# A change to a kernel

A Trainium2 kernel in raw Bass. Each change is traced through the code before it is run; then its result is given, and at the end why.

## The inputs

From the reference program:

~~~python
D_MODEL = 1024
BATCH = 1
SEQ = 256
DEPTH = 1
CHUNK = 64
N_META = 16
Q_BLOCK = 128
ROPE_THETA = 10000.0
NORM_EPS = 1e-6
NEG_INF = -1e30
FOX_HEADS = 8
FOX_HEAD_DIM = 64
DSA_HEADS = 8
Q_RANK = 256
KV_RANK = 128
QK_NOPE_DIM = 64
QK_ROPE_DIM = 32
V_HEAD_DIM = 64
IDX_HEADS = 4
IDX_HEAD_DIM = 64
IDX_ROPE_DIM = 32
IDX_TOPK_MAX = 256
N_EXPERTS = 32
TOP_K = 4
D_EXPERT = D_MODEL
SWIGLU_ALPHA = 1.702
SWIGLU_LIMIT = 7.0
EXPERT_BLOCK = 128
FOX_WIDTH = FOX_HEADS * FOX_HEAD_DIM
DSA_WIDTH = DSA_HEADS * V_HEAD_DIM
IN_SPLITS = (FOX_WIDTH, FOX_WIDTH, FOX_WIDTH, FOX_HEADS, Q_RANK, KV_RANK, QK_ROPE_DIM, IDX_HEAD_DIM, IDX_HEADS, D_MODEL, D_MODEL)
D_IN = sum(IN_SPLITS)
kernel_name = 'hybrid_fox_dsa_moe_meta_layer'
_drawn_inputs = setup_inputs
def setup_inputs(seed: int = 0) -> dict:
    key = jax.random.key(seed)
    ks = jax.random.split(key, 24)
    f32 = jnp.float32
    L = DEPTH
    def nrm(k, shape, scale):
        return jax.random.normal(k, shape, f32) * scale
    def gain(k, shape):
        return 1.0 + 0.02 * jax.random.normal(k, shape, f32)
    return {
        'x': nrm(ks[0], (BATCH, SEQ, D_MODEL), 1.0),
        'meta_tokens': nrm(ks[1], (N_META, D_MODEL), 1.0),
        'norm_mix_g': gain(ks[2], (L, D_MODEL)),
        'w_in': nrm(ks[3], (L, D_MODEL, D_IN), D_MODEL ** -0.5),
        'b_forget': nrm(ks[4], (L, FOX_HEADS), 0.1),
        'q_norm_g': gain(ks[5], (L, Q_RANK)),
        'w_uq': nrm(ks[6], (L, Q_RANK, DSA_HEADS * (QK_NOPE_DIM + QK_ROPE_DIM)), Q_RANK ** -0.5),
        'kv_norm_g': gain(ks[7], (L, KV_RANK)),
        'w_uk': nrm(ks[8], (L, DSA_HEADS, QK_NOPE_DIM, KV_RANK), KV_RANK ** -0.5),
        'w_uv': nrm(ks[9], (L, DSA_HEADS, KV_RANK, V_HEAD_DIM), KV_RANK ** -0.5),
        'w_qidx': nrm(ks[10], (L, Q_RANK, IDX_HEADS * IDX_HEAD_DIM), Q_RANK ** -0.5),
        'kidx_ln_g': gain(ks[11], (L, IDX_HEAD_DIM)),
        'kidx_ln_b': nrm(ks[12], (L, IDX_HEAD_DIM), 0.02),
        'w_branch_a': nrm(ks[13], (L, FOX_WIDTH, D_MODEL), FOX_WIDTH ** -0.5),
        'w_branch_b': nrm(ks[14], (L, DSA_WIDTH, D_MODEL), DSA_WIDTH ** -0.5),
        'w_out': nrm(ks[15], (L, D_MODEL, D_MODEL), D_MODEL ** -0.5),
        'norm_ffn_g': gain(ks[16], (L, D_MODEL)),
        'w_router': nrm(ks[17], (L, D_MODEL, N_EXPERTS), D_MODEL ** -0.5),
        'b_router': nrm(ks[18], (L, N_EXPERTS), 0.01),
        'w_gate_up': nrm(ks[19], (L, N_EXPERTS, D_MODEL, 2 * D_EXPERT), D_MODEL ** -0.5),
        'b_gate_up': nrm(ks[20], (L, N_EXPERTS, 2 * D_EXPERT), 0.01),
        'w_down': nrm(ks[21], (L, N_EXPERTS, D_EXPERT, D_MODEL), D_EXPERT ** -0.5),
        'b_down': nrm(ks[22], (L, N_EXPERTS, D_MODEL), 0.01),
        'norm_final_g': gain(ks[23], (D_MODEL,)),
    }
def setup_inputs(seed=0):
    import zlib
    import numpy as np
    out = dict(_drawn_inputs(seed))
    spreads = {}
    factors = {'kv_norm_g': 3.241, 'b_gate_up': 8.0, 'b_down': 8.0, 'norm_final_g': 2.904}
    for name, (base, spread) in spreads.items():
        noise = np.random.default_rng([zlib.crc32(name.encode()), seed]).standard_normal(out[name].shape)
        drawn = base * np.exp(spread * noise) if base else spread * noise
        out[name] = jnp.asarray(drawn.astype(out[name].dtype))
    for name, factor in factors.items():
        out[name] = (out[name] * factor).astype(out[name].dtype)
    return out
~~~

## The kernel

This version passes the check below. Parts that the changes do not touch are left out, as marked.

~~~python
import concourse.bass as bass
from concourse import mybir
from contextlib import ExitStack
P = 128
D = 1024
SEQ = 256
META = 16
KEYS = META + SEQ
CH = D // P
HEADS = 8
HD = 64
NOPE, ROPE = 64, 32
QK = NOPE + ROPE
QRANK, KVRANK = 256, 128
IH, ID = 4, 64
TOPK_SEL = 64
EXPERTS, TOPK = 32, 4
ARENA = 31800
CAP = 64
PAIRS = EXPERTS // 2
RCOLS = EXPERTS + 2
EPS = 1e-6
# ... lines 23 to 26 left out
MID = 8 + QRANK + KVRANK + ROPE + ID + IH
# ... lines 28 to 31 left out
TILES = [(P, META), (P, META + P), (META, 0)]
WIDTH = [META + P, META + 2 * P]
K_ID, K_LT, K_ONE, K_FM, K_CM, K_IOTA, K_COS, K_SIN = 0, 128, 256, 384, 656, 928, 992, 1040
# ... lines 35 to 44 stand in the diff
V_MIX, V_FFN, V_Q, V_KV, V_ROWS = 0, 8, 16, 18, 19
def mixer_jobs():
    jobs = ["vec"]
# ... lines 48 to 50 left out
    jobs += [("ka", k) for k in range(4)]
    jobs += [("cqT", 0), ("ckvT", 0)]
    jobs += [("qa", k) for k in range(4)]
# ... lines 54 to 62 stand in the diff
    for i in range(len(items) + 2):
        if i < len(items):
            jobs.append(("S", i))
# ... lines 66 to 77 left out
def build(nc, x, meta, w_in, b_forget, w_uq, w_uk, w_uv, w_qidx, kln_g, kln_b, w_a, w_b, w_out,
# ... lines 79 to 86 left out
    with ctx:
# ... lines 88 to 92 left out
        kst = sb("kst", KCOLS)
        h1 = sb("h1", 2 * D)
# ... lines 95 to 102 left out
        st = sb("st", 64)
# ... lines 104 to 110 left out
        at = [0]
        def take(n):
            at[0] += n
# ... lines 114 to 141 stand in the diff
        vb = take(3 * 512).rearrange("p (t n) -> p t n", t=3)
        kaT = take(4 * KEYS).rearrange("p (c k) -> p c k", c=4)
# ... lines 144 to 149 stand in the diff
        wq = gaS.rearrange("p (c n) -> p c n", c=2)
        qtok = gbS.rearrange("p (t n) -> p t n", t=2)
# ... lines 152 to 156 left out
        isc = isc.rearrange("p (t k) -> p t k", t=2)
        wrk = wrk.rearrange("p (t k) -> p t k", t=2)
        selb = selb.rearrange("p (t k) -> p t k", t=2)
        pr = pr.rearrange("p (t k) -> p t k", t=3)
        sm = sm.rearrange("p (t k) -> p t k", t=3)
# ... lines 162 to 168 stand in the diff
        xg = take(CH * P).rearrange("p (c j) -> p c j", c=CH)
        gl = take(2 * D).rearrange("p (e n) -> p e n", e=2)
        glu = take(2 * 512).rearrange("p (e n) -> p e n", e=2)
        lin = take(2 * 512).rearrange("p (e n) -> p e n", e=2)
        sg = take(2 * 512).rearrange("p (e n) -> p e n", e=2)
        act = take(2 * 512).rearrange("p (e n) -> p e n", e=2)
        yr = take(D)
        pick = take(2 * P).rearrange("p (t j) -> p t j", t=2)
        pickg = take(2 * P).rearrange("p (t j) -> p t j", t=2)
        pickgT = take(2 * P)
# ... lines 179 to 186 stand in the diff
        fmask = kst[:, K_FM:K_FM + KEYS]
        cmask = kst[:, K_CM:K_CM + KEYS]
# ... lines 189 to 191 left out
        psum = ctx.enter_context(nc.psum_tensor("psum", [P, 8 * 512], f32))
        bank = [psum[:, n * 512:(n + 1) * 512] for n in range(8)]
        def banks(a, b):
            return psum[:, a * 512:b * 512]
        s_x = sem("x_loaded")
        s_vec = sem("vectors_loaded")
        s_idn = sem("identity_loaded")
# ... lines 199 to 203 left out
        slot_loaded = [sem(f"slot{n}_loaded") for n in range(ESLOT)]
        slot_used = [sem(f"slot{n}_used") for n in range(ESLOT)]
# ... lines 206 to 208 left out
        s_ss = sem("x_squares_summed")
        s_ms = sem("x_mean_square_ready")
        s_sd = sem("x_deviation_ready")
        s_xs = sem("x_scaled")
# ... lines 213 to 229 left out
        s_mg = sem("merged_ready")
# ... lines 231 to 242 left out
        s_gl = sem("gate_up_rows_in_sbuf")
        s_tf = sem("gate_up_transposed")
        s_pick0 = sem("first_pick_ready")
        s_pick = sem("gated_pick_ready")
        s_gath = sem("pair_gathered")
        s_xg = sem("gathered_in_sbuf")
        s_pgf = sem("gated_pick_transposed")
        s_pgt = sem("gated_pick_in_sbuf")
        s_glu = sem("glu_clamped")
        s_sig = sem("sigmoid_ready")
        s_act = sem("activation_ready")
        s_y = sem("down_rows_in_sbuf")
        s_sc = sem("rows_scattered")
        s_acc = sem("rows_added")
        s_fss = sem("final_squares_summed")
        s_fms = sem("final_mean_square_ready")
        s_fsd = sem("final_deviation_ready")
# ... lines 260 to 263 left out
        s_moe = sem("vector_expert_step")
        block = ctx.enter_context(nc.Block())
        def job_bank(name):
            return bank[JOB[name] % ROT]
        def fill_begin(pe, name):
            n = JOB[name]
            if n >= ROT:
                pe.wait_ge(emptied[n % ROT], n // ROT)
        def fill_end(last, name):
            last.then_inc(filled[JOB[name] % ROT], 1)
        def wait_filled(eng, name):
            eng.wait_ge(filled[JOB[name] % ROT], JOB[name] // ROT + 1)
        def empty_end(last, name):
# ... lines 277 to 291 stand in the diff
            if n >= NSLOT:
                wait_filled(sp, LAST_READ[n - NSLOT])
            sp.dma_start(dst, src).then_inc(slot_loaded[n % NSLOT], 16)
# ... lines 295 to 301 left out
        def _(sp):
# ... lines 303 to 308 stand in the diff
                in_cols(sp, 2 + k, C_KA + 256 * k, 256)
# ... lines 310 to 317 left out
            for k in range(2):
                in_rows(sp, 16 + k, w_a, 256 * k)
            for k in range(2):
# ... lines 321 to 361 stand in the diff
            sp.wait_ge(s_out, 32)
        @block.gpsimd
        def _(pool):
            nc.gpsimd.memset(st[:], 1.0).then_inc(s_clear, 1)
            nc.gpsimd.memset(mid[:, 2, :], 0.0).then_inc(s_clear, 1)
            pool.dma_start(braw, b_gu[0]).then_inc(s_bias, 16)
            pool.dma_start(kst[:, P:KCOLS], consts[:, P:KCOLS]).then_inc(s_kst, 16)
            for dst, src in ((bfor, b_forget), (klng, kln_g), (klnb, kln_b), (brt, b_router)):
                pool.dma_start(dst[:], src.broadcast_to([P, dst.shape[1]])).then_inc(s_late, 16)
# ... lines 371 to 379 left out
        def _(sc):
            row = [0]
            def vec(dram, rows):
# ... lines 383 to 389 stand in the diff
            vec(kv_norm_g, 1)
            sc.wait_ge(s_clear, 1)
# ... lines 392 to 401 stand in the diff
            def strips_out(name, dst, width):
# ... lines 403 to 415 left out
            sc.activation(e, e, ACT.Exp, scale=-1.0).then_inc(s_ach, 1)
            sc.wait_ge(s_ach, 2)
            sc.activation(e, e, ACT.Ln, bias=1.0).then_inc(s_fl, 1)
# ... lines 419 to 429 left out
            sc.activation(st[:, 8:16], st[:, 8:16], ACT.Sqrt).then_inc(s_msd, 1)
# ... lines 431 to 438 left out
            for k in range(4):
                name = ("kc", k)
                wait_filled(sc, name)
# ... lines 442 to 447 stand in the diff
            for n in range(2 * IH):
                t, h = divmod(n, IH)
# ... lines 450 to 452 left out
                wait_filled(sc, name)
# ... lines 454 to 461 stand in the diff
                    copy_out(("qT", t, n), qcat[0:QK, 4 * n:4 * n + 4, t * P:(t + 1) * P],
# ... lines 463 to 466 left out
            def output_tile(n):
                sc.wait_ge(s_pv, 4 * n + 4)
                dst = (oaT if n < 2 else obT)[:, :, (n % 2) * P:(n % 2 + 1) * P]
                sc.activation(dst, bank[6 + n % 2].rearrange("p (c k) -> p c k", c=4), ACT.Copy).then_inc(s_on, 1)
            for i, (b, t, h) in enumerate(ITEMS):
# ... lines 472 to 478 left out
                if i % 2 == 1:
                    name = ("gate", i // 2)
                    dst = (gaS if i < 16 else gbS)[:, i // 2 % CH, :]
# ... lines 482 to 486 left out
            sc.activation(st[:, 60:61], st[:, 61:62], ACT.Sqrt)
# ... lines 488 to 494 stand in the diff
            sc.dma_start(bdn, b_dn[0]).then_inc(s_bdn, 16)
            sc.dma_start(gfin, norm_final_g.rearrange("(a n) -> a n", a=1).broadcast_to([P, D])).then_inc(s_gfin, 16)
            for t in range(2):
                sc.wait_ge(s_rmx, t + 1)
                sc.activation(rk[:, 64 + 32 * t:96 + 32 * t], rk[:, 32 * t:32 * t + 32], ACT.Exp,
                              bias=st[:, 24 + t:25 + t]).then_inc(s_rex, 1)
            sc.wait_ge(s_np, 1)
            n_pass = sc.value_load(npi[0:1, 0:1], min_val=1, max_val=SEQ // CAP)
# ... lines 503 to 525 stand in the diff
            chain = [0]
            def link(ins):
                chain[0] += 1
                ins.then_inc(s_dch, 1)
                dve.wait_ge(s_dch, chain[0])
            def scaled(dst, src, vec, cols):
                return v.tensor_tensor(dst, src, vec.unsqueeze(2).broadcast_to([P] + cols), ALU.mult)
            def rope4(dst1, dst2, x1, x2, c, s, tmp):
# ... lines 534 to 539 left out
                return v.tensor_tensor(dst2, c_, d_, ALU.add)
            dve.wait_ge(s_x, 48)
# ... lines 542 to 557 stand in the diff
                    wait_filled(dve, name)
                    cs = 4 if t < 2 else CH
                    src = job_bank(name)[:, 0:cs * rows].rearrange("p (c k) -> p c k", c=cs)
                    empty_end(scaled(xnT[:, 4 * n:4 * n + cs, col:col + rows], src,
                                     vT[:, V_MIX + 4 * n:V_MIX + 4 * n + cs], [cs, rows]), name)
            wait_filled(dve, "bias")
            empty_end(v.tensor_copy(biasT[:], job_bank("bias")), "bias")
            dve.wait_ge(s_late, 80)
            for t in range(3):
                wait_emptied(dve, ("mid", t))
            z = logf[:, 0, :].rearrange("p (t h) -> p t h", t=3)
            v.tensor_tensor(z, mid[:, :, M_F:M_F + HEADS], bfor[:].unsqueeze(1).broadcast_to([P, 3, HEADS]),
                            ALU.add).then_inc(s_fz, 1)
# ... lines 571 to 608 left out
            empty_end(v.tensor_scalar(ckvT, job_bank(("ckvT", 0))[:, 0:KEYS], vT[:, V_KV:V_KV + 1], None,
                                      ALU.mult), ("ckvT", 0))
# ... lines 611 to 687 left out
            for m in range(4):
# ... lines 689 to 697 left out
                v.tensor_tensor(a, a, b_, ALU.add).then_inc(s_mg, 1)
            rk3 = rank[:].rearrange("p (t e) -> p t e", t=2)
            gt3 = gates[:].rearrange("p (t e) -> p t e", t=2)
            def pick_pair(col):
                for t in range(2):
                    ins = v.tensor_tensor(pick[:, t, :].rearrange("p (e j) -> p e j", e=2),
                                          iota.unsqueeze(1).broadcast_to([P, 2, CAP]),
                                          rk3[:, t, col].unsqueeze(2).broadcast_to([P, 2, CAP]), ALU.is_equal)
                return ins
            def gate_pair(col):
                for t in range(2):
                    ins = v.tensor_tensor(pickg[:, t, :].rearrange("p (e j) -> p e j", e=2),
                                          pick[:, t, :].rearrange("p (e j) -> p e j", e=2),
                                          gt3[:, t, col].unsqueeze(2).broadcast_to([P, 2, CAP]), ALU.mult)
                return ins
# ... lines 713 to 720 stand in the diff
            msk = rk[:, 192:256]
            def add_projected(t, n):
                name = ("out", t, n)
                wait_filled(dve, name)
                dst = h1[:, t * D + 512 * n:t * D + 512 * (n + 1)]
                empty_end(v.tensor_tensor(dst, dst, job_bank(name), ALU.add), name)
            def features_out(t, n):
                name = ("hT", t, n)
                wait_filled(dve, name)
                src = job_bank(name).rearrange("p (c k) -> p c k", c=4)
                empty_end(scaled(hT[:, 4 * n:4 * n + 4, t * P:(t + 1) * P], src,
                                 vT[:, V_FFN + 4 * n:V_FFN + 4 * n + 4], [4, P]), name)
            def row_scale(t):
                dve.wait_ge(s_hss, t + 1)
                v.tensor_scalar(st[:, 22 + t:23 + t], st[:, 20 + t:21 + t], 1.0 / D, EPS, ALU.mult,
                                ALU.add).then_inc(s_hms, 1)
# ... lines 737 to 790 left out
            gate_pair(slice(0, 2)).then_inc(s_pick, 1)
# ... lines 792 to 794 left out
            n_pass = dve.value_load(npi[0:1, 0:1], min_val=1, max_val=SEQ // CAP)
# ... lines 796 to 846 stand in the diff
        def _(pe):
            mm = nc.tensor.matmul
            tr = nc.tensor.transpose
# ... lines 850 to 856 stand in the diff
            pe.wait_ge(s_vec, 64)
            fill_end(tr(job_bank("vec")[:, 0:V_ROWS], vraw[0:V_ROWS, :], ident[0:V_ROWS, 0:V_ROWS]), "vec")
            for t, (rows, col) in enumerate(TILES):
                pe.wait_ge(s_xs, t + 1)
# ... lines 861 to 898 left out
            meta_strips(("mid", 2), q, lambda j, c: win(j // 2, half)[:, c, (j % 2) * q:(j % 2 + 1) * q])
# ... lines 900 to 950 left out
            wait_emptied(pe, ("cqT", 0))
# ... lines 952 to 959 left out
            wait_emptied(pe, ("ckvT", 0))
            wait_emptied(pe, "ukT")
            for k in range(4):
                name = ("kc", k)
# ... lines 964 to 969 stand in the diff
                fill_begin(pe, name)
                for h in range(IH):
# ... lines 972 to 975 left out
            for t in range(2):
                wait_emptied(pe, ("qiT", t))
                for h in range(IH):
                    name = ("dots", t, h)
# ... lines 980 to 994 stand in the diff
                    name = ("qT", t, n)
                    fill_begin(pe, name)
# ... lines 997 to 1070 left out
            for b, (kind, src, s0) in enumerate((("ba", oaT, 16), ("bb", obT, 18))):
# ... lines 1072 to 1074 left out
                for m in range(4):
                    name = (kind, m)
                    fill_begin(pe, name)
                    for k in range(2):
                        for c in range(4):
                            w = slot(s0 + c // 2).rearrange("p (k n) -> p k n", k=2)[:, c % 2, :]
                            ins = mm(job_bank(name)[:, k * SEQ:(k + 1) * SEQ],
# ... lines 1082 to 1094 stand in the diff
                fill_end(ins, name)
            def residual_features(t, n):
# ... lines 1097 to 1133 left out
            def gather():
                for c in range(CH):
                    for t in range(2):
                        ins = mm(bank[c // 4][:, (c % 4) * P:(c % 4 + 1) * P],
                                 hs[:, t, c * P:(c + 1) * P], pick[:, t, :], start=t == 0, stop=t == 1)
                ins.then_inc(s_gath, 1)
# ... lines 1140 to 1154 left out
            for t in range(2):
# ... lines 1156 to 1222 stand in the diff
def _constants(np):
# ... lines 1224 to 1231 left out
    half = ROPE // 2
    inv = (np.float32(10000.0) ** (-np.arange(half, dtype=np.float32) / np.float32(half))).astype(np.float32)
    for t, (rows, col) in enumerate(TILES):
# ... lines 1235 to 1238 left out
def kernel(**inputs):
# ... lines 1240 to 1245 left out
    for name in _INS:
        a = _np.ascontiguousarray(inputs[name])
        arrays[f"in_{name}"] = a
        aps[name] = nc.dram_tensor(f"in_{name}", a.shape, _mybir.dt.from_np(a.dtype), kind="ExternalInput").ap()
    consts = _constants(_np)
    arrays["consts"] = consts
    aps["consts"] = nc.dram_tensor("consts", consts.shape, _mybir.dt.float32, kind="ExternalInput").ap()
# ... lines 1253 to 1260 left out
~~~

## The check

Each version is built for the chip and then run in the instruction-level simulator with its race detector on. The run must end, and the outputs must be finite and agree with the reference within bounds. A version can fail by a data race, a semaphore race, a deadlock, NaN or inf, wrong values, a read of memory that it has not written, or a refusal by the build. The simulator fills memory that was never written with NaN and refuses most reads of bytes that still belong to an earlier tile.

## Change 1, to the kernel above

~~~diff
--- before.py
+++ after.py
@@ -35,10 +35,12 @@
 KCOLS = 1088
 SLOT = 2048
 NSLOT = 8
-ESLOT = 12
+ESLOT = 16
 MIX_LOADS = 24
 PAIR_LOADS = 24
-USES = PAIR_LOADS // ESLOT
+UNROLL = 2
+TURNS = PAIRS // UNROLL
+USES = UNROLL * PAIR_LOADS // ESLOT
 LAST_READ = [("mid", 2)] * 2 + [("ka", 1), ("ka", 3), ("qa", 1), ("qa", 3)] + [("va", 2)] * 2 \
     + [("gate", 2 * m + 1) for m in range(8)] + [("ba", 3)] * 2 + [("bb", 3)] * 2 \
     + [("out", 1, 1)] * 4
@@ -54,9 +56,10 @@
     jobs += [("kkT", 0), "FT"]
     jobs += [("q", t, n) for t in range(2) for n in range(2)]
     jobs += [("kc", k) for k in range(4)]
+    jobs += [("va", 0)]
     jobs += [("qiT", t) for t in range(2)]
     jobs += [("dots", t, h) for t in range(2) for h in range(IH)]
-    jobs += [("va", t) for t in range(3)]
+    jobs += [("va", 1), ("va", 2)]
     jobs += [("qT", t, n) for t in range(2) for n in range(2)]
     jobs += [("vb", t) for t in range(3)]
     items = attention_items()
@@ -114,28 +117,22 @@
             assert at[0] <= ARENA, at[0]
             return arena[:, at[0] - n:at[0]]
         xs = take(3 * D)
-        xnT = take(CH * KEYS).rearrange("p (c k) -> p c k", c=CH)
         qaT = take(4 * SEQ).rearrange("p (c k) -> p c k", c=4)
+        mid = take(3 * MID).rearrange("p (t n) -> p t n", t=3)
+        qiT = take(IH * SEQ).rearrange("p (h k) -> p h k", h=IH)
+        wuv = take(512)
+        wuk = take(512)
+        cqT = take(2 * SEQ).rearrange("p (c k) -> p c k", c=2)
+        ckvT = take(KEYS)
+        kk = take(3 * 96).rearrange("p (t n) -> p t n", t=3)
+        sq = take(3 * 96)
+        logf = take(4 * 24)
         gaS = take(CH * SEQ)
         gbS = take(CH * SEQ)
         oaT = take(4 * SEQ).rearrange("p (c k) -> p c k", c=4)
         obT = take(4 * SEQ).rearrange("p (c k) -> p c k", c=4)
-        mid = take(3 * MID).rearrange("p (t n) -> p t n", t=3)
-        qiT = take(IH * SEQ).rearrange("p (h k) -> p h k", h=IH)
-        kiT = take(KEYS)
-        wuv = take(512)
-        wuk = take(512)
-        ukT = take(512)
-        cqT = take(2 * SEQ).rearrange("p (c k) -> p c k", c=2)
-        ckvT = take(KEYS)
-        kk = take(3 * 96).rearrange("p (t n) -> p t n", t=3)
-        sq = take(3 * 96)
-        isc = take(2 * KEYS)
-        wrk = take(2 * KEYS)
-        selb = take(2 * KEYS)
-        sm = take(3 * KEYS)
-        logf = take(4 * 24)
-        tail = at[0]
+        at[0] = tail = 15 * D
+        xnT = take(CH * KEYS).rearrange("p (c k) -> p c k", c=CH)
         qcat = take(HEADS * SEQ)
         kcat = take(HEADS * KEYS)
         va = take(3 * 512).rearrange("p (t n) -> p t n", t=3)
@@ -144,6 +141,13 @@
         nF = take(KEYS)
         pT = take(4 * 384)
         pr = take(3 * KEYS)
+        sm = take(3 * KEYS)
+        selb = take(2 * KEYS)
+        isc = take(2 * KEYS)
+        wrk = take(2 * KEYS)
+        ukT = take(512)
+        kiT = take(KEYS)
+        assert at[0] - tail >= (ESLOT - NSLOT) * SLOT
         more = arena[:, tail:tail + (ESLOT - NSLOT) * SLOT]
         rel = oaT.rearrange("p c k -> p (c k)")[:, 0:3 * KEYS]
         braw = qcat[0:EXPERTS, :]
@@ -162,7 +166,6 @@
         rel = rel.rearrange("p (t k) -> p t k", t=3)
         pT = pT.rearrange("p (b t k) -> p b t k", b=4, t=3)
         logf = logf.rearrange("p (a n) -> p a n", a=4)
-        ARENA_USED = at[0]
         at[0] = 0
         hs = take(2 * D).rearrange("p (t n) -> p t n", t=2)
         hT = take(CH * SEQ).rearrange("p (c k) -> p c k", c=CH)
@@ -179,8 +182,8 @@
         gfin = take(D)
         bdn = take(D)[0:EXPERTS, :]
         gatesT = take(2 * P)[0:EXPERTS, :]
-        fin = take(2 * D).rearrange("p (t n) -> p t n", t=2)
-        assert at[0] <= tail and more.shape[1] == (ESLOT - NSLOT) * SLOT
+        fin = gl.rearrange("p e n -> p (e n)").rearrange("p (t n) -> p t n", t=2)
+        assert at[0] <= tail
         ident = kst[:, K_ID:K_ID + P]
         ltri = kst[:, K_LT:K_LT + P]
         ones = kst[:, K_ONE:K_ONE + P]
@@ -277,15 +280,18 @@
             last.then_inc(emptied[JOB[name] % ROT], 1)
         def wait_emptied(eng, name):
             eng.wait_ge(emptied[JOB[name] % ROT], JOB[name] // ROT + 1)
-        def gate_up_done(eng, g, e):
-            k = 8 * e + 7
-            eng.wait_ge(slot_used[k % ESLOT], g * USES + (k // ESLOT + 1))
-        def down_done(eng, g):
-            eng.wait_ge(slot_used[(PAIR_LOADS - 1) % ESLOT], g * USES + USES)
+        def gate_up_done(eng, turn, u, e):
+            k = PAIR_LOADS * u + 8 * e + 7
+            eng.wait_ge(slot_used[place(k)], turn * USES + (k // ESLOT + 1))
+        def down_done(eng, turn, u):
+            k = PAIR_LOADS * u + PAIR_LOADS - 1
+            eng.wait_ge(slot_used[place(k)], turn * USES + (k // ESLOT + 1))
         def slot(n):
             return ring[:, (n % NSLOT) * SLOT:(n % NSLOT + 1) * SLOT]
+        def place(k):
+            return (k + NSLOT) % ESLOT
         def eslot(k):
-            n = k % ESLOT
+            n = place(k)
             return ring[:, n * SLOT:(n + 1) * SLOT] if n < NSLOT else more[:, (n - NSLOT) * SLOT:(n - NSLOT + 1) * SLOT]
         w_in_v = w_in[0].rearrange("(c p) n -> p c n", p=P)
         def load(sp, n, dst, src):
@@ -303,6 +309,7 @@
             sp.dma_start(h1[:, 0:D], x[0, 0:P, :]).then_inc(s_x, 16)
             sp.dma_start(h1[:, D:2 * D], x[0, P:2 * P, :]).then_inc(s_x, 16)
             sp.dma_start(xs[0:META, 2 * D:3 * D], meta).then_inc(s_x, 16)
+            sp.dma_start(kst[:, 0:P], consts[:, 0:P]).then_inc(s_idn, 16)
             in_cols(sp, 0, C_MID, MID // 2)
             in_cols(sp, 1, C_MID + MID // 2, MID // 2)
             for k in range(2):
@@ -321,41 +328,42 @@
                 in_rows(sp, 18 + k, w_b, 256 * k)
             for k in range(4):
                 in_rows(sp, 20 + k, w_out, 256 * k)
-            def expert_load(i, k):
+            def expert_load(j, kk):
+                u, k = divmod(kk, PAIR_LOADS)
+                pair = j * (2 * UNROLL) + 2 * u
                 if k < 16:
-                    src = w_gu[0, bass.ds(i * 2 + k // 8, 1), (k % 8) * P:(k % 8 + 1) * P, :]
-                    sp.dma_start(eslot(k), src.rearrange("e p n -> p (e n)")).then_inc(slot_loaded[k % ESLOT], 16)
+                    src = w_gu[0, bass.ds(pair + k // 8, 1), (k % 8) * P:(k % 8 + 1) * P, :]
+                    sp.dma_start(eslot(kk), src.rearrange("e p n -> p (e n)")).then_inc(slot_loaded[place(kk)], 16)
                 else:
                     r = 2 * P * ((k - 16) // 2)
-                    src = w_dn[0, bass.ds(i * 2 + k % 2, 1), r:r + 2 * P, :]
-                    sp.dma_start(eslot(k).rearrange("p (k n) -> p k n", k=2),
-                                 src.rearrange("e (k p) n -> p (e k) n", p=P)).then_inc(slot_loaded[k % ESLOT], 16)
-            def rest_of_pair(g, i):
-                for k in range(ESLOT, PAIR_LOADS):
-                    sp.wait_ge(slot_used[k % ESLOT], g * USES + k // ESLOT)
-                    expert_load(i, k)
-            def whole_pass(g0):
-                with sp.Fori(0, PAIRS - 1) as i:
-                    rest_of_pair(g0 + i, i)
-                    for k in range(ESLOT):
-                        sp.wait_ge(slot_used[k], (g0 + i) * USES + USES)
-                        expert_load(i + 1, k)
-                rest_of_pair(g0 + (PAIRS - 1), PAIRS - 1)
+                    src = w_dn[0, bass.ds(pair + k % 2, 1), r:r + 2 * P, :]
+                    sp.dma_start(eslot(kk).rearrange("p (k n) -> p k n", k=2),
+                                 src.rearrange("e (k p) n -> p (e k) n", p=P)).then_inc(slot_loaded[place(kk)], 16)
+            def rest_of_turn(turn, j):
+                for kk in range(ESLOT, UNROLL * PAIR_LOADS):
+                    sp.wait_ge(slot_used[place(kk)], turn * USES + kk // ESLOT)
+                    expert_load(j, kk)
+            def whole_pass(turn0):
+                with sp.Fori(0, TURNS - 1) as j:
+                    rest_of_turn(turn0 + j, j)
+                    for kk in range(ESLOT):
+                        sp.wait_ge(slot_used[place(kk)], (turn0 + j) * USES + USES)
+                        expert_load(j + 1, kk)
+                rest_of_turn(turn0 + (TURNS - 1), TURNS - 1)
             sp.wait_ge(s_pv, len(ITEMS) // 2)
-            for k in range(NSLOT, ESLOT):
-                expert_load(0, k)
-            for k in range(NSLOT):
-                wait_filled(sp, LAST_READ[MIX_LOADS - NSLOT + k])
-                expert_load(0, k)
+            for kk in range(ESLOT):
+                if place(kk) < NSLOT:
+                    wait_filled(sp, LAST_READ[MIX_LOADS - NSLOT + place(kk)])
+                expert_load(0, kk)
             whole_pass(0)
             sp.wait_ge(s_np, 1)
             n_pass = sp.value_load(npi[0:1, 0:1], min_val=1, max_val=SEQ // CAP)
             with sp.If(n_pass > 1):
                 with sp.Fori(1, n_pass) as b:
-                    for k in range(ESLOT):
-                        sp.wait_ge(slot_used[k], b * (PAIRS * USES))
-                        expert_load(0, k)
-                    whole_pass(b * PAIRS)
+                    for kk in range(ESLOT):
+                        sp.wait_ge(slot_used[place(kk)], b * (TURNS * USES))
+                        expert_load(0, kk)
+                    whole_pass(b * TURNS)
             for t in range(2):
                 sp.wait_ge(s_fin, t + 1)
                 sp.dma_start(out[0, t * P:(t + 1) * P, :], fin[:, t, :]).then_inc(s_out, 16)
@@ -383,7 +391,6 @@
                 sc.dma_start(vraw[row[0]:row[0] + rows, :],
                              dram.rearrange("a (c p) -> (a c) p", p=P)).then_inc(s_vec, 16)
                 row[0] += rows
-            sc.dma_start(kst[:, 0:P], consts[:, 0:P]).then_inc(s_idn, 16)
             vec(norm_mix_g, CH)
             vec(norm_ffn_g, CH)
             vec(q_norm_g, 2)
@@ -392,10 +399,12 @@
             sc.activation(st[:, 60:61], st[:, 61:62], ACT.Sqrt)
             sc.wait_ge(s_x, 48)
             sc.activation(xs[:, 0:D], h1[:, 0:D], ACT.Square, accum_out=st[:, 0:1]).then_inc(s_ss, 1)
+            sc.wait_ge(s_ms, 1)
+            sc.activation(st[:, 3:5], st[:, 3:5], ACT.Sqrt).then_inc(s_sd, 1)
             sc.activation(qtok[0:META, 0, :], xs[0:META, 2 * D:3 * D], ACT.Square,
                           accum_out=st[0:META, 2:3]).then_inc(s_ss, 1)
-            sc.wait_ge(s_ms, 1)
-            sc.activation(st[:, 3:6], st[:, 3:6], ACT.Sqrt).then_inc(s_sd, 1)
+            sc.wait_ge(s_ms, 2)
+            sc.activation(st[:, 5:6], st[:, 5:6], ACT.Sqrt).then_inc(s_sd, 1)
             def copy_out(name, dst, src):
                 wait_filled(sc, name)
                 empty_end(sc.activation(dst, src, ACT.Copy), name)
@@ -442,6 +451,7 @@
                 sc.activation(kcat[0:NOPE, 2 * k, :], job_bank(name)[0:64, 0:KEYS], ACT.Copy)
                 empty_end(sc.activation(kcat[0:NOPE, 2 * k + 1, :], job_bank(name)[64:128, 0:KEYS],
                                         ACT.Copy), name)
+            copy_out(("va", 0), va[:, 0, :], job_bank(("va", 0)))
             for t in range(2):
                 copy_out(("qiT", t), qiT[0:ID, :, t * P:(t + 1) * P],
                          job_bank(("qiT", t))[0:ID, :].rearrange("p (h k) -> p h k", h=IH))
@@ -454,8 +464,7 @@
                 ins = sc.activation(rel[:, n % 3, 0:WIDTH[t]], job_bank(name)[:, 0:WIDTH[t]], ACT.Relu,
                                     scale=IH ** -0.5 * ID ** -0.5)
                 empty_end(ins, name)
-            for t in range(2):
-                copy_out(("va", t), va[:, t, :], job_bank(("va", t)))
+            copy_out(("va", 1), va[:, 1, :], job_bank(("va", 1)))
             strips_out(("va", 2), va, P)
             for t in range(2):
                 for n in range(2):
@@ -488,7 +497,7 @@
             for t in range(2):
                 for n in range(2):
                     wait_emptied(sc, ("out", t, n))
-                sc.activation(fin[:, t, :], h1[:, t * D:(t + 1) * D], ACT.Square,
+                sc.activation(gl[:, 0, 0:D], h1[:, t * D:(t + 1) * D], ACT.Square,
                               accum_out=st[:, 20 + t:21 + t]).then_inc(s_hss, 1)
                 sc.wait_ge(s_hms, t + 1)
                 sc.activation(st[:, 22 + t:23 + t], st[:, 22 + t:23 + t], ACT.Sqrt).then_inc(s_hsd, 1)
@@ -503,23 +512,26 @@
             sc.wait_ge(s_gtf, 1)
             sc.activation(gatesT, bank[2][0:EXPERTS, 0:2 * P], ACT.Copy).then_inc(s_gt, 1)
             with sc.Fori(0, n_pass) as b:
-                with sc.Fori(0, PAIRS) as i:
-                    g = sc.snap(b * PAIRS + i)
-                    sc.wait_ge(s_pgf, g + 1)
-                    sc.activation(pickgT, bank[0][:, 0:2 * P], ACT.Copy).then_inc(s_pgt, 1)
-                    for e in range(2):
-                        gate_up_done(sc, g, e)
-                        sc.activation(gl[:, e, :], banks(2 + 2 * e, 4 + 2 * e), ACT.Copy).then_inc(s_gl, 1)
-                        sc.wait_ge(s_glu, g * 2 + (e + 1))
-                        sc.activation(sg[:, e, :], glu[:, e, :], ACT.Sigmoid, scale=1.702).then_inc(s_sig, 1)
-                    down_done(sc, g)
-                    sc.activation(yr, banks(2, 4), ACT.Copy).then_inc(s_y, 1)
-            sc.wait_ge(s_acc, n_pass * PAIRS + 1)
-            for t in range(2):
+                with sc.Fori(0, TURNS) as j:
+                    turn = sc.snap(b * TURNS + j)
+                    for u in range(UNROLL):
+                        g = turn * UNROLL + u
+                        sc.wait_ge(s_pgf, g + 1)
+                        sc.activation(pickgT, bank[0][:, 0:2 * P], ACT.Copy).then_inc(s_pgt, 1)
+                        for e in range(2):
+                            gate_up_done(sc, turn, u, e)
+                            sc.activation(gl[:, e, :], banks(2 + 2 * e, 4 + 2 * e), ACT.Copy).then_inc(s_gl, 1)
+                            sc.wait_ge(s_glu, g * 2 + (e + 1))
+                            sc.activation(sg[:, e, :], glu[:, e, :], ACT.Sigmoid, scale=1.702).then_inc(s_sig, 1)
+                        down_done(sc, turn, u)
+                        sc.activation(yr, banks(2, 4), ACT.Copy).then_inc(s_y, 1)
+            sc.activation(st[:, 60:61], st[:, 61:62], ACT.Sqrt)
+            for t in range(2):
+                sc.wait_ge(s_acc, n_pass * (2 * PAIRS) + (t + 3))
                 sc.activation(hs[:, t, :], h1[:, t * D:(t + 1) * D], ACT.Square,
                               accum_out=st[:, 28 + t:29 + t]).then_inc(s_fss, 1)
-            sc.wait_ge(s_fms, 1)
-            sc.activation(st[:, 30:32], st[:, 30:32], ACT.Sqrt).then_inc(s_fsd, 1)
+                sc.wait_ge(s_fms, t + 1)
+                sc.activation(st[:, 30 + t:31 + t], st[:, 30 + t:31 + t], ACT.Sqrt).then_inc(s_fsd, 1)
         @block.vector
         def _(dve):
             v = nc.vector
@@ -542,16 +554,21 @@
             dve.wait_ge(s_clear, 1)
             link(v.tensor_tensor_reduce(out=xs[:, D:2 * D], in0=h1[:, D:2 * D], in1=h1[:, D:2 * D], scale=1.0,
                                         scalar=0.0, op0=ALU.mult, op1=ALU.add, accum_out=st[:, 1:2]))
+            for n, tiles in enumerate(((0, 1), (2,))):
+                a, e = tiles[0], tiles[-1] + 1
+                dve.wait_ge(s_ss, n + 1)
+                v.tensor_scalar(st[:, 3 + a:3 + e], st[:, a:e], 1.0 / D, EPS, ALU.mult,
+                                ALU.add).then_inc(s_ms, 1)
+                dve.wait_ge(s_sd, n + 1)
+                link(v.reciprocal(st[:, 3 + a:3 + e], st[:, 3 + a:3 + e]))
+                for t in tiles:
+                    rows = TILES[t][0]
+                    src = h1[:, t * D:(t + 1) * D] if t < 2 else xs[0:META, 2 * D:3 * D]
+                    v.tensor_scalar(xs[0:rows, t * D:(t + 1) * D], src, st[0:rows, 3 + t:4 + t], None,
+                                    ALU.mult).then_inc(s_xs, 1)
             wait_filled(dve, "vec")
             empty_end(v.tensor_copy(vT[:], job_bank("vec")[:, 0:V_ROWS]), "vec")
-            dve.wait_ge(s_ss, 2)
-            v.tensor_scalar(st[:, 3:6], st[:, 0:3], 1.0 / D, EPS, ALU.mult, ALU.add).then_inc(s_ms, 1)
-            dve.wait_ge(s_sd, 1)
-            link(v.reciprocal(st[:, 3:6], st[:, 3:6]))
-            for t, (rows, _) in enumerate(TILES):
-                src = h1[:, t * D:(t + 1) * D] if t < 2 else xs[0:META, 2 * D:3 * D]
-                v.tensor_scalar(xs[0:rows, t * D:(t + 1) * D], src, st[0:rows, 3 + t:4 + t], None,
-                                ALU.mult).then_inc(s_xs, 1)
+            wait_emptied(dve, "vec")
             for t, (rows, col) in enumerate(TILES):
                 for n in range(2 if t < 2 else 1):
                     name = ("xT", t, n)
@@ -713,8 +730,11 @@
             def gathered():
                 scaled(xg, banks(0, 2).rearrange("p (c j) -> p c j", c=CH), vT[:, V_FFN:V_FFN + CH],
                        [CH, P]).then_inc(s_xg, 1)
-            def add_rows():
-                v.tensor_tensor(h1[:], h1[:], banks(4, 8), ALU.add).then_inc(s_acc, 1)
+            def add_rows(n):
+                for t in range(2):
+                    dve.wait_ge(s_sc, n * 2 + (t + 1))
+                    half = h1[:, t * D:(t + 1) * D]
+                    v.tensor_tensor(half, half, banks(4 + 2 * t, 6 + 2 * t), ALU.add).then_inc(s_acc, 1)
             lg = rk[:, 0:64].rearrange("p (t e) -> p t e", t=2)
             ex = rk[:, 64:128]
             wk = rk[:, 128:192]
@@ -796,51 +816,53 @@
             bias = biasT[:].rearrange("p (m e) -> p m e", e=EXPERTS)
             dve.wait_ge(s_gath, 1)
             gathered()
-            dve.wait_ge(s_sc, 1)
-            add_rows()
-            dve.wait_ge(s_acc, 1)
+            add_rows(0)
+            dve.wait_ge(s_acc, 2)
             STEPS = 9
             with dve.Fori(0, n_pass) as b:
-                with dve.Fori(0, PAIRS) as i:
-                    g = dve.snap(b * PAIRS + i)
-                    first = dve.snap(g * STEPS + b)
+                with dve.Fori(0, TURNS) as j:
+                    turn = dve.snap(b * TURNS + j)
+                    first = dve.snap(turn * (UNROLL * STEPS) + b)
                     step = [0]
                     def mlink(ins):
                         step[0] += 1
                         ins.then_inc(s_moe, 1)
                         dve.wait_ge(s_moe, first + step[0])
-                    dve.wait_ge(s_pgf, g + 1)
-                    mlink(pick_pair(bass.ds(i * 2 + 2, 2)))
-                    gate_pair(bass.ds(i * 2 + 2, 2)).then_inc(s_pick, 1)
-                    for e in range(2):
-                        rows = banks(6, 8).rearrange("p (m j) -> p m j", m=8)
-                        def with_bias(dst, src, m):
-                            return v.tensor_tensor(
-                                dst.rearrange("p (m j) -> p m j", m=8), src,
-                                bias[:, m:m + 8, bass.ds(i * 2 + e, 1)].broadcast_to([P, 8, CAP]), ALU.add)
-                        dve.wait_ge(s_tf, g * 2 + (e + 1))
-                        mlink(with_bias(glu[:, e, :], rows[:, :, 0:CAP], 0))
-                        v.tensor_scalar(glu[:, e, :], glu[:, e, :], 7.0, None, ALU.min).then_inc(s_glu, 1)
-                        mlink(with_bias(lin[:, e, :], rows[:, :, CAP:2 * CAP], 8))
-                        mlink(v.tensor_scalar(lin[:, e, :], lin[:, e, :], 7.0, -7.0, ALU.min, ALU.max))
-                        dve.wait_ge(s_sig, g * 2 + (e + 1))
-                        mlink(v.scalar_tensor_tensor(lin[:, e, :], lin[:, e, :], 1.0, glu[:, e, :],
-                                                     ALU.add, ALU.mult))
-                        v.tensor_tensor(act[:, e, :], lin[:, e, :], sg[:, e, :], ALU.mult).then_inc(s_act, 1)
-                    dve.wait_ge(s_gath, g + 2)
-                    gathered()
-                    dve.wait_ge(s_sc, g + 2)
-                    add_rows()
-                    dve.wait_ge(s_acc, g + 2)
-                    assert step[0] == STEPS
+                    for u in range(UNROLL):
+                        g = turn * UNROLL + u
+                        pair = j * (2 * UNROLL) + 2 * u
+                        dve.wait_ge(s_pgf, g + 1)
+                        mlink(pick_pair(bass.ds(pair + 2, 2)))
+                        gate_pair(bass.ds(pair + 2, 2)).then_inc(s_pick, 1)
+                        for e in range(2):
+                            rows = banks(6, 8).rearrange("p (m j) -> p m j", m=8)
+                            def with_bias(dst, src, m):
+                                return v.tensor_tensor(
+                                    dst.rearrange("p (m j) -> p m j", m=8), src,
+                                    bias[:, m:m + 8, bass.ds(pair + e, 1)].broadcast_to([P, 8, CAP]), ALU.add)
+                            dve.wait_ge(s_tf, g * 2 + (e + 1))
+                            mlink(with_bias(glu[:, e, :], rows[:, :, 0:CAP], 0))
+                            v.tensor_scalar(glu[:, e, :], glu[:, e, :], 7.0, None, ALU.min).then_inc(s_glu, 1)
+                            mlink(with_bias(lin[:, e, :], rows[:, :, CAP:2 * CAP], 8))
+                            mlink(v.tensor_scalar(lin[:, e, :], lin[:, e, :], 7.0, -7.0, ALU.min, ALU.max))
+                            dve.wait_ge(s_sig, g * 2 + (e + 1))
+                            mlink(v.scalar_tensor_tensor(lin[:, e, :], lin[:, e, :], 1.0, glu[:, e, :],
+                                                         ALU.add, ALU.mult))
+                            v.tensor_tensor(act[:, e, :], lin[:, e, :], sg[:, e, :], ALU.mult).then_inc(s_act, 1)
+                        dve.wait_ge(s_gath, g + 2)
+                        gathered()
+                        add_rows(g + 1)
+                        dve.wait_ge(s_acc, g * 2 + 4)
+                    assert step[0] == UNROLL * STEPS
                 v.tensor_scalar(rank[:], rank[:], -float(CAP), None, ALU.add).then_inc(s_moe, 1)
-                dve.wait_ge(s_moe, (b * PAIRS + PAIRS) * STEPS + (b + 1))
-            dve.wait_ge(s_fss, 2)
-            v.tensor_scalar(st[:, 30:32], st[:, 28:30], 1.0 / D, EPS, ALU.mult, ALU.add).then_inc(s_fms, 1)
-            dve.wait_ge(s_fsd, 1)
-            link(v.reciprocal(st[:, 30:32], st[:, 30:32]))
+                dve.wait_ge(s_moe, (b * TURNS + TURNS) * (UNROLL * STEPS) + (b + 1))
             dve.wait_ge(s_gfin, 16)
             for t in range(2):
+                dve.wait_ge(s_fss, t + 1)
+                v.tensor_scalar(st[:, 30 + t:31 + t], st[:, 28 + t:29 + t], 1.0 / D, EPS, ALU.mult,
+                                ALU.add).then_inc(s_fms, 1)
+                dve.wait_ge(s_fsd, t + 1)
+                link(v.reciprocal(st[:, 30 + t:31 + t], st[:, 30 + t:31 + t]))
                 v.scalar_tensor_tensor(fin[:, t, :], h1[:, t * D:(t + 1) * D], st[:, 30 + t:31 + t], gfin,
                                        ALU.mult, ALU.mult).then_inc(s_fin, 1)
         @block.tensor
@@ -850,7 +872,7 @@
             def loaded(n):
                 pe.wait_ge(slot_loaded[n % NSLOT], 16 * (n // NSLOT + 1))
             def used(last, n):
-                last.then_inc(slot_used[n % ESLOT], 1)
+                last.then_inc(slot_used[place(n)], 1)
             def win(n, width=256):
                 return slot(n)[:, 0:CH * width].rearrange("p (c n) -> p c n", c=CH)
             pe.wait_ge(s_idn, 16)
@@ -964,6 +986,17 @@
                 fill_begin(pe, name)
                 fill_end(mm(job_bank(name)[:, 0:KEYS], ukT[:, k * P:(k + 1) * P], ckvT, start=True,
                             stop=True), name)
+            def fox_values(t):
+                name = ("va", t)
+                rows, col = TILES[t]
+                fill_begin(pe, name)
+                for s in range(2):
+                    loaded(6 + s)
+                    for c in range(CH):
+                        ins = mm(job_bank(name)[:, s * 256:(s + 1) * 256], xnT[:, c, col:col + rows],
+                                 win(6 + s)[:, c, :], start=c == 0, stop=c == CH - 1)
+                fill_end(ins, name)
+            fox_values(0)
             pe.wait_ge(s_qr, 4)
             for t in range(2):
                 name = ("qiT", t)
@@ -980,15 +1013,7 @@
                     fill_begin(pe, name)
                     fill_end(mm(job_bank(name)[:, 0:WIDTH[t]], qiT[0:ID, h, t * P:(t + 1) * P],
                                 kiT[0:ID, 0:WIDTH[t]], start=True, stop=True), name)
-            for t, (rows, col) in enumerate(TILES[0:2]):
-                name = ("va", t)
-                fill_begin(pe, name)
-                for s in range(2):
-                    loaded(6 + s)
-                    for c in range(CH):
-                        ins = mm(job_bank(name)[:, s * 256:(s + 1) * 256], xnT[:, c, col:col + rows],
-                                 win(6 + s)[:, c, :], start=c == 0, stop=c == CH - 1)
-                fill_end(ins, name)
+            fox_values(1)
             meta_strips(("va", 2), P, lambda j, c: win(6 + j // 2)[:, c, (j % 2) * P:(j % 2 + 1) * P])
             for t in range(2):
                 for n in range(2):
@@ -1082,13 +1107,13 @@
                                      w[:, (2 * m + k) * P:(2 * m + k + 1) * P], src[:, c, :],
                                      start=c == 0, stop=c == 3)
                     fill_end(ins, name)
-            pe.wait_ge(s_mg, 4)
-            for n in range(20, 24):
-                loaded(n)
             def project(t, n):
                 name = ("out", t, n)
                 fill_begin(pe, name)
                 for c in range(CH):
+                    if t == 0 and n == 0 and c % 2 == 0:
+                        pe.wait_ge(s_mg, c // 2 + 1)
+                        loaded(20 + c // 2)
                     w = slot(20 + c // 2).rearrange("p (k n) -> p k n", k=2)[:, c % 2, :]
                     ins = mm(job_bank(name), gaS[:, c, t * P:(t + 1) * P], w[:, n * 512:(n + 1) * 512],
                              start=c == 0, stop=c == CH - 1)
@@ -1156,67 +1181,72 @@
                 for n in range(2):
                     ins = mm(bank[4 + 2 * t + n], gatesT[:, t * P:(t + 1) * P], bdn[:, n * 512:(n + 1) * 512],
                              start=True, stop=True)
-            ins.then_inc(s_sc, 1)
+                ins.then_inc(s_sc, 1)
+            def expert_pair(turn, u):
+                g = turn * UNROLL + u
+                base = PAIR_LOADS * u
+                def arrived(k):
+                    n = place(base + k)
+                    before = MIX_LOADS // NSLOT if n < NSLOT else 0
+                    pe.wait_ge(slot_loaded[n], turn * (16 * USES) + 16 * (before + (base + k) // ESLOT + 1))
+                def features(e):
+                    pe.wait_ge(s_gl, g * 2 + (e + 1))
+                    for m in range(CH):
+                        ins = tr(bank[6 + m // 4][:, (m % 4) * P:(m % 4 + 1) * P],
+                                 gl[:, e, m * P:(m + 1) * P], ident)
+                    ins.then_inc(s_tf, 1)
+                pe.wait_ge(s_xg, g + 1)
+                pe.wait_ge(s_pick, g + 1)
+                for t in range(2):
+                    ins = tr(bank[0][:, t * P:(t + 1) * P], pickg[:, t, :], ident)
+                ins.then_inc(s_pgf, 1)
+                for e in range(2):
+                    if e == 1:
+                        pe.wait_ge(s_acc, g * 2 + 2)
+                    for c in range(CH):
+                        k = 8 * e + c
+                        arrived(k)
+                        for n in range(2):
+                            for h in range(2):
+                                ins = mm(bank[2 + 2 * e + n][h * CAP:(h + 1) * CAP, :],
+                                         xg[:, c, e * CAP:(e + 1) * CAP],
+                                         eslot(base + k)[:, h * D + n * 512:h * D + (n + 1) * 512],
+                                         start=c == 0, stop=c == CH - 1)
+                        used(ins, base + k)
+                        if e == 1 and c == 1:
+                            features(0)
+                pe.wait_ge(s_pick, g + 2)
+                pe.wait_ge(s_pgt, g + 1)
+                gather()
+                pe.wait_ge(s_act, g * 2 + 1)
+                features(1)
+                pe.wait_ge(s_act, g * 2 + 2)
+                for c in range(CH):
+                    for e in range(2):
+                        if c % 2 == 0:
+                            arrived(16 + 2 * (c // 2) + e)
+                    for n in range(2):
+                        for e in range(2):
+                            k = base + 16 + 2 * (c // 2) + e
+                            ins = mm(bank[2 + n][e * CAP:(e + 1) * CAP, :],
+                                     act[:, e, c * CAP:(c + 1) * CAP],
+                                     eslot(k)[:, (c % 2) * D + n * 512:(c % 2) * D + (n + 1) * 512],
+                                     start=c == 0, stop=c == CH - 1)
+                            if c % 2 and n:
+                                used(ins, k)
+                pe.wait_ge(s_y, g + 1)
+                for t in range(2):
+                    for n in range(2):
+                        ins = mm(bank[4 + 2 * t + n], pickgT[:, t * P:(t + 1) * P],
+                                 yr[:, n * 512:(n + 1) * 512], start=True, stop=True)
+                    ins.then_inc(s_sc, 1)
             pe.wait_ge(s_np, 1)
             n_pass = pe.value_load(npi[0:1, 0:1], min_val=1, max_val=SEQ // CAP)
             with pe.Fori(0, n_pass) as b:
-                with pe.Fori(0, PAIRS) as i:
-                    g = pe.snap(b * PAIRS + i)
-                    def arrived(k):
-                        n = k % ESLOT
-                        before = MIX_LOADS // NSLOT if n < NSLOT else 0
-                        pe.wait_ge(slot_loaded[n], g * (16 * USES) + 16 * (before + k // ESLOT + 1))
-                    def features(e):
-                        pe.wait_ge(s_gl, g * 2 + (e + 1))
-                        for m in range(CH):
-                            ins = tr(bank[6 + m // 4][:, (m % 4) * P:(m % 4 + 1) * P],
-                                     gl[:, e, m * P:(m + 1) * P], ident)
-                        ins.then_inc(s_tf, 1)
-                    pe.wait_ge(s_xg, g + 1)
-                    pe.wait_ge(s_pick, g + 1)
-                    for t in range(2):
-                        ins = tr(bank[0][:, t * P:(t + 1) * P], pickg[:, t, :], ident)
-                    ins.then_inc(s_pgf, 1)
-                    for e in range(2):
-                        if e == 1:
-                            pe.wait_ge(s_acc, g + 1)
-                        for c in range(CH):
-                            k = 8 * e + c
-                            arrived(k)
-                            for n in range(2):
-                                for u in range(2):
-                                    ins = mm(bank[2 + 2 * e + n][u * CAP:(u + 1) * CAP, :],
-                                             xg[:, c, e * CAP:(e + 1) * CAP],
-                                             eslot(k)[:, u * D + n * 512:u * D + (n + 1) * 512],
-                                             start=c == 0, stop=c == CH - 1)
-                            used(ins, k)
-                            if e == 1 and c == 1:
-                                features(0)
-                    pe.wait_ge(s_pick, g + 2)
-                    pe.wait_ge(s_pgt, g + 1)
-                    gather()
-                    pe.wait_ge(s_act, g * 2 + 1)
-                    features(1)
-                    pe.wait_ge(s_act, g * 2 + 2)
-                    for c in range(CH):
-                        for e in range(2):
-                            if c % 2 == 0:
-                                arrived(16 + 2 * (c // 2) + e)
-                        for n in range(2):
-                            for e in range(2):
-                                k = 16 + 2 * (c // 2) + e
-                                ins = mm(bank[2 + n][e * CAP:(e + 1) * CAP, :],
-                                         act[:, e, c * CAP:(c + 1) * CAP],
-                                         eslot(k)[:, (c % 2) * D + n * 512:(c % 2) * D + (n + 1) * 512],
-                                         start=c == 0, stop=c == CH - 1)
-                                if c % 2 and n:
-                                    used(ins, k)
-                    pe.wait_ge(s_y, g + 1)
-                    for t in range(2):
-                        for n in range(2):
-                            ins = mm(bank[4 + 2 * t + n], pickgT[:, t * P:(t + 1) * P],
-                                     yr[:, n * 512:(n + 1) * 512], start=True, stop=True)
-                    ins.then_inc(s_sc, 1)
+                with pe.Fori(0, TURNS) as j:
+                    turn = pe.snap(b * TURNS + j)
+                    for u in range(UNROLL):
+                        expert_pair(turn, u)
 _INS = ['x', 'meta_tokens', 'w_in', 'b_forget', 'w_uq', 'w_uk', 'w_uv', 'w_qidx', 'kidx_ln_g', 'kidx_ln_b',
         'w_branch_a', 'w_branch_b', 'w_out', 'norm_mix_g', 'norm_ffn_g', 'q_norm_g', 'kv_norm_g',
         'w_router', 'b_router', 'w_gate_up', 'b_gate_up', 'w_down', 'b_down', 'norm_final_g']
~~~

### Trace

1. The diff in order.
- Constants: `ESLOT` 12→16, `UNROLL` 2, `TURNS` 8, `USES` 48/16 = 3.
- Jobs: `("va", 0)` moves ahead of `qiT`.
- Arena: low part repacked, `tail = 15 * D`; `xnT`, `sm`, `selb`, `isc`, `wrk`, `ukT` and `kiT` now lie above the tail, under `more`; `fin` aliases `gl`.
- Slots: `place(k)`, `gate_up_done` and `down_done` take `turn, u`.
- SP: the identity load moves here from ACT; expert loads are unrolled by two pairs.
- ACT: input norm split in two; `va` copies reordered; square scratch moves to `gl`; expert loop by turns; final norm per half, with a new `s_acc` count.
- DVE: norm split, `wait_emptied(dve, "vec")`, `add_rows(n)` in halves, loop by turns, final norm per half.
- PE: `fox_values`, `project` waits inside its loop, `s_sc` once per half, `expert_pair`.

2. Does the arena still fit? Low part in words: xs 3072, qaT 4096, mid (3·492) 5572, qiT 6596, wuv 7108, wuk 7620, cqT 8132, ckvT 8404, kk 8692, sq 8980, logf 9076, gaS 11124, gbS 13172, oaT 14196, obT 15220, below 15360. High part: xnT 17536, qcat 19584, kcat 21760, va 23296, vb 24832, kaT 25920, nF 26192, pT 27728, pr 28544, sm 29360, selb 29904, isc 30448, wrk 30992, ukT 31504, kiT 31776, against `ARENA` 31800. In bytes that is 127104 of 127200. The height above the tail is 16416, and `more` needs 16384. Expert part: hs 2048, hT 4096, xg 5120, gl 7168, glu 8192, lin 9216, sg 10240, act 11264, yr 12288, picks 13056, gfin 14080, bdn 15104, gatesT 15360; `assert at[0] <= tail` holds with equality. The build's asserts pass.

3. Can the expert prefetch overwrite `xnT`, which now lies under `more`? Loads kk = 0..7 go to slots 8..15 after `sp.wait_ge(s_pv, len(ITEMS) // 2)`. ACT's `4 * n + 4` reaches 16 at n = 3, so this covers every PV group. The last readers of `xnT` are the gate matmuls on PE. The Trainium skill's TensorE page states that matmuls start and complete in program order, so gates issued before the last PV are covered. The exact PE order stands in omitted lines, so no fault is shown there.

4. Input norm. ACT's first Square raises `s_ss` to 1; DVE has linked column 1, then forms columns 3:5 and raises `s_ms` to 1. ACT takes the root (`s_sd` 1), then squares the meta rows (`s_ss` 2); DVE waits for 2, forms column 5, and ACT waits `s_ms` 2. Is column 2 written on rows 16..127? Yes, by `memset(st[:], 1.0)`, with `s_clear` awaited. DVE overwrites the meta rows only after `s_sd` 2, hence after ACT read them. The identity on SP still raises `s_idn` by 16, which PE awaits. `vT` is read only after `wait_emptied(dve, "vec")`.

5. `va` order: the job list, PE (`fox_values(0)` after `kc`) and ACT (the copy after `kc`) agree. `qiT` and `dots` follow, then `va` 1 and 2. The bank counts follow `JOB`, and loads 6 and 7 are still retired by `("va", 2)`.

6. Slot counts, turn 0. kk = 0 → slot 8, kk = 8 → slot 0, kk = 16 → slot 8 again, kk = 47 → slot 7. PE's `arrived` wants 16·(0+0+1) for kk = 0 and 16·(3+0+1) for kk = 8; the ring slots carry 24/8 = 3 mixer loads, so both match. The refill kk = 16 waits `slot_used[8]` ≥ 1, given by `used(ins, 0)`. `down_done` at u = 0: k = 23, slot 15, count 2 (uses 7 and 23). At u = 1: k = 47, slot 7, count 3 (15, 31, 47). `gate_up_done` at u = 1, e = 1: k = 39, slot 15, count 3. A middle turn adds 3 per slot on each side. In the last turn, `rest_of_turn(turn0 + (TURNS - 1), TURNS - 1)` loads pairs up to pair = 28 + 2 = 30, experts 30 and 31. The picks reach columns 32 and 33, within `RCOLS` 34.

7. `s_sc` and the halves. The bias scatter now increments once per t, giving 2; each pair adds 2. DVE `add_rows(0)` waits 1 and 2; `add_rows(g + 1)` waits 2g+3 and 2g+4. PE's second scatter half uses banks 6 and 7 while DVE reads 4 and 5, so the banks are distinct. PE reuses 4..7 after `pe.wait_ge(s_acc, g * 2 + 2)`.

8. `s_acc`, counted by hand. The only printed increments are in `add_rows`: `v.tensor_tensor(half, half, banks(...), ALU.add).then_inc(s_acc, 1)`, twice per call.
- After `add_rows(0)`: 2, and DVE waits 2.
- Pair g = 0: 4, and DVE waits g·2+4 = 4.
- Pair g = 7: 18, and DVE waits 18.
- Pair g = 15, one pass: 34, and DVE waits 34.

The total is 32·n_pass + 2. DVE's own waits match that total exactly, as the earlier one-per-call counts did.

9. Does ACT's final wait meet this? The line is `sc.wait_ge(s_acc, n_pass * (2 * PAIRS) + (t + 3))`. With n_pass = 1 and t = 0 it asks for 32 + 3 = 35; t = 1 asks for 36. The counter stops at 34. With n_pass = 4 it asks for 131 against 130. Could a later `add_rows` supply it? After the loop DVE has only the `rank` update inside b, then `s_gfin`, then `dve.wait_ge(s_fss, t + 1)`; no call remains. The earlier wait, `n_pass * PAIRS + 1`, equalled the earlier total of 1 + 16·n_pass, so no unseen increment was counted on.

10. Consequence: ACT never issues the Square that increments `s_fss`. DVE blocks at `s_fss` ≥ 1, so `s_fin` stays 0, and SP blocks at `sp.wait_ge(s_fin, t + 1)`. Nothing outside this ring can release it.

11. Remaining places. `fin` over `gl`: PE's last transposes of `gl` precede the last `s_sc` on the same engine, which DVE awaited. `gl` as square scratch covers words 5120..6144, old `mid` and `qiT`, whose readers are long done once `("out", t, n)` is emptied. `project` waits `s_mg` to 4 and loads 20..23 within its first group; the later groups follow it on PE.

12. Weighing: space, slot turns and the scatter halves close by their counts. The final `s_acc` wait exceeds the total by 1 for t = 0 and by 2 for t = 1, on every schedule and for every n_pass. No earlier certain fault was found, so the run is forecast to stop with ACT, DVE and SP waiting on each other.

Verdict before the run: it deadlocks (chance of passing: 3 in 100).

### Result

The version deadlocked.

~~~text
DeadlockException: Deadlock detected!
simulate(): machine quiescent with 14 timeline(s) still parked — deadlock:
  The program has branches, so an instruction said to be still to come may never run.
  Core 0: ACT is stuck at I-1343 (Activation, kernel.py:531): rows_added (Sem200) is 34 and must be >= 35. Everything found on this core that adds to it has run; DVE I-2290 (TensorTensor, kernel.py:737) is the last in program order.
  Core 0: DVE is stuck at I-
~~~

## Trying a fix

Steps 8 and 9 found this fault. ACT is stuck at I-1343 with `rows_added` (Sem200) at 34 where 35 is asked, one pass and t = 0; DVE I-2290 is the last adder. The DVE line is cut. The repair must ask for 33 and 34.

~~~diff
--- before.py
+++ after.py
@@ -528,5 +528,5 @@
             sc.activation(st[:, 60:61], st[:, 61:62], ACT.Sqrt)
             for t in range(2):
-                sc.wait_ge(s_acc, n_pass * (2 * PAIRS) + (t + 3))
+                sc.wait_ge(s_acc, n_pass * (2 * PAIRS) + (t + 1))
                 sc.activation(hs[:, t, :], h1[:, t * D:(t + 1) * D], ACT.Square,
                               accum_out=st[:, 28 + t:29 + t]).then_inc(s_fss, 1)
~~~

For t = 0 the wait now counts the last add into the first half of `h1`, for t = 1 the add into the second, which is the final total. The new overlap is ACT squaring one half while DVE adds into the other; the bytes are disjoint, and DVE's increments follow each other in order. The final norm and `fin` over `gl` have not yet run, so a hidden fault there remains possible but seems unlikely. Chance of passing: 90 in 100.

The patched version passed the check.

The pass confirms that the final norm and the writes to `fin` over `gl`, which the failing run never reached, run to the end in the check; the patched version was not run on a chip. The patch cures the fault: each wait now names the add of the half that ACT squares. It gives up nothing of the change, and the half-by-half overlap stays. The try says that the repair must ask for 33 and 34, which is too strict: a wait for 34 before both halves would also be met, and 33 for the first half is what keeps the overlap. The other printed waits on `s_acc` need no mending.

## Why change 1 failed

The deciding rule comes from the code: a wait must not ask for more increments than can run before it. Before the change, one increment per `add_rows` call and a closing wait equal to that total kept these lines live. A chip would hang as well; the Trainium skill's page on debugging hangs names unsatisfiable semaphore waits as a usual cause. The chip case was not run.

The trace in hindsight. The forecast was right. Steps 8 and 9 decided it, and their counts hold against the message; step 10 follows the stall on to DVE and SP. The ring of step 10 and the mutual wait of step 12 are in fact a chain: SP waits on DVE, DVE waits on ACT, and ACT waits for a count that no instruction still to come can raise, as step 9 shows. Step 3 on the readers of `xnT` leaned on the PE order in left-out lines, and step 11 on the last readers of old `mid` and `qiT` likewise. The patched version changes only the closing wait and passes, so the arena, slot counts and scatter halves raised no objection in that check; this settles nothing about the chip.

To carry over. When a change alters how often a semaphore is raised, recount its total and its value after each increment, and compare every wait on every engine with the increments that can run before it, a closing wait after a loop included.
